# Row-wise infinity norm: fixed table of tail load widths, last 128 rows split off one per partition, and their result transposed into a single-row store

A Trainium2 kernel in Tile, reviewed for correctness before it was run.

## The reference

~~~python
import numpy as np
def setup_inputs():
    return {
        "x": np.random.randn(8192, 8192).astype(np.float32),
    }
def reference(x: np.ndarray) -> np.ndarray:
    return np.linalg.norm(x, ord=np.inf, axis=1)
import numpy as _np_drawn
_drawn = setup_inputs
def setup_inputs():
    _np_drawn.random.seed(28297910)
    return _drawn()
~~~

## The kernel before

This version passed the check below.

~~~python
from contextlib import ExitStack
import concourse.bass as bass
import concourse.tile as tile
from concourse import mybir
from concourse._compat import with_exitstack
P = 128
R = 2
RING = 3 * 16384
APART = 2048
SEMS = 5
LOAD = (1.1775e-3, 0.073)
REDUCE = (1.0417e-3, 0.060)
SPARE = 0.08
ROWS = 18
FIRST = 768
SNAP = 0.6
GRAIN = 64
IDLE = 2
def tail_loads(n_cols, big):
    slack = 0.0
    lag = REDUCE[0] * FIRST + REDUCE[1]
    loads = []
    end = ROWS * n_cols
    def take(top, bottom, most):
        nonlocal slack
        w = 0
        n = 0
        spare = SPARE if loads else 0
        while True:
            n += 1
            start = max(bottom, (top - 1) // n_cols * n_cols - (n - 1) * n_cols)
            fit = int((lag + slack - spare - REDUCE[1] * n) / REDUCE[0])
            w = max(w, min(fit, top - start) // GRAIN * GRAIN)
            if fit <= top - start or start <= bottom:
                break
        w = max(GRAIN, min(w, most, top - bottom))
        row = (top - w + n_cols - 1) // n_cols * n_cols
        if top - row >= SNAP * w or (w == most and top > row):
            w = top - row
        n = (top - 1) // n_cols - (top - w) // n_cols + 1
        slack += (LOAD[0] - REDUCE[0]) * w + LOAD[1] - REDUCE[1] * n
        loads.append((top - w, w))
        return top - w
    ends = [take(end, end - n_cols, FIRST), take(end - n_cols, end - 2 * n_cols, n_cols)]
    for top, bottom in zip(ends, (end - n_cols, 0)):
        while top > bottom:
            top = take(top, bottom, big)
    return loads[::-1]
class Pieces:
    def __init__(self, tc, ring):
        self.tc, self.nc, self.ring, self.head = tc, tc.nc, ring, 0
        self.sems = [tc.alloc_semaphore(f"loaded{i}") for i in range(SEMS)]
        self.started = self.reduced = 0
        self.last = []
    def room(self, w):
        if self.head + w > RING:
            self.head = 0
        at = self.head
        self.head += w
        return at
    def load(self, at, w, src):
        i = self.started
        self.started += 1
        ins = self.nc.sync.dma_start(out=self.ring[:, at : at + w], in_=src)
        ins.then_inc(self.sems[i % SEMS], 16)
        self.tc.no_tile_sem_insts.add(ins.ins.name)
        self.tc.declare_no_dep(ins.ins, group="loads", reason="a reduction stands in between")
        self.tc.add_to_no_dep_group("loads", ins.ins)
        if i >= SEMS:
            self.tc.add_manual_dep(
                ins.ins,
                self.last[i - SEMS].name,
                mybir.DependencyInfo(mybir.DependencyClass.Sync, mybir.DependencyReason.DATA),
                reason="the semaphore counts one load at a time",
            )
    def reduce(self, pairs):
        i = self.reduced
        self.reduced += 1
        for k, (dst, src) in enumerate(pairs):
            ins = self.nc.vector.tensor_reduce(
                out=dst,
                in_=src,
                axis=mybir.AxisListType.X,
                op=mybir.AluOpType.max,
                apply_absolute_value=True,
            )
            if k:
                self.tc.keep_in_program_order(ins)
            else:
                ins.wait_op(self.sems[i % SEMS], 16 * (i // SEMS + 1), "sem-ge")
            self.tc.declare_no_dep(ins.ins, group="loads", reason="waits on the load's semaphore")
        self.last.append(ins.ins)
        return ins
@with_exitstack
def kernel_body(
    ctx: ExitStack,
    tc: tile.TileContext,
    x: bass.AP,
    out: bass.AP,
):
    nc = tc.nc
    f32 = mybir.dt.float32
    n_rows, n_cols = x.shape
    tail = tail_loads(n_cols, R * n_cols)
    split = n_rows - ROWS * P
    n_big = split // (R * P)
    x_big = x[:split].rearrange("(p t r) m -> t p (r m)", p=P, r=R)
    x_tail = x[split:].rearrange("(p r) m -> p (r m)", p=P)
    single = ctx.enter_context(tc.tile_pool(name="single", bufs=1))
    ring = single.tile([P, RING + APART], f32)
    res_big = single.tile([P, n_big, R], f32)
    res_tail = single.tile([P, ROWS], f32)
    idle = single.tile([1, IDLE], f32)
    pieces = Pieces(tc, ring)
    for t in range(n_big):
        at = pieces.room(R * n_cols)
        pieces.load(at, R * n_cols, x_big[t])
        buf = ring[:, at : at + R * n_cols]
        pieces.reduce([(res_big[:, t, :], buf.rearrange("p (r m) -> p r m", r=R))])
    parts = []
    for i, (start, w) in enumerate(tail):
        c = 0
        while c < w:
            row = (start + c) // n_cols
            n = min(w - c, (row + 1) * n_cols - start - c)
            parts.append((row, i, c, n))
            c += n
    of_row = [[q for q in parts if q[0] == row] for row in range(ROWS)]
    spots, behind, dst = {}, {}, {}
    at = RING
    for row, own in enumerate(of_row):
        if row == ROWS - 1:
            spots[own[-1][1]] = at
            at += own[-1][3]
            for q in own[:-1]:
                dst[q] = ring[:, at : at + 1]
                at += 1
            behind[own[-1]] = len(own) - 1
            dst[own[-1]] = res_tail[:, row : row + 1]
        elif len(own) == 1:
            dst[own[0]] = res_tail[:, row : row + 1]
        else:
            some = single.tile([P, len(own)], f32, name=f"parts{row}")
            for k, q in enumerate(own):
                dst[q] = some[:, k : k + 1]
    assert at <= RING + APART and len(behind) == 1
    for i, (start, w) in enumerate(tail):
        at = spots[i] if i in spots else pieces.room(w)
        pieces.load(at, w, x_tail[:, start : start + w])
        done = pieces.reduce(
            [
                (dst[q], ring[:, at + q[2] : at + q[2] + q[3] + behind.get(q, 0)])
                for q in parts
                if q[1] == i
            ]
        )
        for row in range(ROWS - 1):
            if len(of_row[row]) > 1 and of_row[row][-1][1] == i:
                best = dst[of_row[row][0]]
                more = [dst[q] for q in of_row[row][1:]]
                while more:
                    two, more = more[:2], more[2:]
                    to = best if more else res_tail[:, row : row + 1]
                    combined = nc.gpsimd.tensor_scalar(
                        out=to,
                        in0=best,
                        scalar1=two[0],
                        scalar2=two[1] if len(two) == 2 else None,
                        op0=mybir.AluOpType.max,
                        **(dict(op1=mybir.AluOpType.max) if len(two) == 2 else {}),
                    )
                    tc.add_to_no_dep_group("combined", combined.ins)
    tc.declare_fence(done.ins, group="loads")
    for i in range(IDLE):
        tc.keep_in_program_order(nc.vector.memset(idle[:, i : i + 1], 0.0))
    early = nc.scalar.dma_start(
        out=out[:split].rearrange("(p q) -> p q", p=P), in_=res_big.rearrange("p t r -> p (t r)")
    )
    out_tail = out[split:].rearrange("(p r) -> p r", p=P)
    middle = nc.scalar.dma_start(
        out=out_tail[:, : ROWS - 2], in_=res_tail[:, : ROWS - 2]
    )
    for store in (early, middle):
        tc.add_manual_dep(
            store.ins,
            pieces.last[-3].name,
            mybir.DependencyInfo(mybir.DependencyClass.Sync, mybir.DependencyReason.DATA),
            reason="not beside the last load",
        )
    seen = nc.sync.keepalive_nop([nc.sync.lower_ap(res_tail[:, ROWS - 2 : ROWS - 1])])
    tc.keep_in_program_order(seen)
    tc.no_tile_sem_insts.add(seen.ins.name)
    tc.add_to_no_dep_group("seen", seen.ins)
    last = nc.sync.dma_start(out=out_tail[:, ROWS - 2 :], in_=res_tail[:, ROWS - 2 :])
    tc.declare_no_dep(last.ins, group="combined", reason="SyncE has waited for GpSimd")
    tc.declare_fence(last.ins, group="seen")
_INS = ['x']
_OUTS = [((8192,), 'float32')]
def kernel(**inputs):
    import numpy as _np
    import concourse.bacc as _bacc
    import concourse.tile as _tile
    from concourse import mybir as _mybir
    from concourse.bass_utils import run_bass_kernel_spmd as _run
    nc = _bacc.Bacc("TRN2", target_bir_lowering=False, num_devices=1)
    arrays, args = {}, []
    for name in _INS:
        a = _np.ascontiguousarray(inputs[name])
        if a.dtype.kind in "iu":
            a = a.astype(_np.int64)
        arrays[f"in_{name}_dram"] = a
        args.append(nc.dram_tensor(f"in_{name}_dram", a.shape, _mybir.dt.from_np(a.dtype), kind="ExternalInput").ap())
    for i, (shape, dtype) in enumerate(_OUTS):
        dt = _mybir.dt.from_np(_np.dtype(dtype))
        args.append(nc.dram_tensor(f"out_{i}_dram", shape, dt, kind="ExternalOutput").ap())
    with _tile.TileContext(nc) as tc:
        kernel_body(tc, *args)
    r = _run(nc, [arrays], core_ids=[0])
    got = tuple(r.results[0][f"out_{i}_dram"] for i in range(len(_OUTS)))
    return got[0]
~~~

## The change

The kernel streams an 8192 by 8192 fp32 matrix through an SBUF ring and takes the absolute maximum of every row. This version replaces the computed tail schedule with a fixed list of load widths. It gives the final 128 rows their own layout, one row per partition, and keeps the end of the previous row's work just before the very last load. The last results are transposed on the Vector engine into one partition, so that the closing store is one contiguous 512-byte write.

~~~diff
--- before.py
+++ after.py
@@ -7,46 +7,12 @@
 R = 2
 RING = 3 * 16384
 APART = 2048
 SEMS = 5
-LOAD = (1.1775e-3, 0.073)
-REDUCE = (1.0417e-3, 0.060)
-SPARE = 0.08
-ROWS = 18
-FIRST = 768
-SNAP = 0.6
-GRAIN = 64
+ROWS = 17
+TAIL = [11392, 15744, 14016, 12480, 11136, 9856, 8832, 7872, 6976, 6208, 5440, 4864, 4352, 3840]
+TAIL += [3456, 3008, 2688, 2432, 2112, 1856, 832, 1536, 1344, 1152, 1024, 896, 768, 704, 640]
 IDLE = 2
-def tail_loads(n_cols, big):
-    slack = 0.0
-    lag = REDUCE[0] * FIRST + REDUCE[1]
-    loads = []
-    end = ROWS * n_cols
-    def take(top, bottom, most):
-        nonlocal slack
-        w = 0
-        n = 0
-        spare = SPARE if loads else 0
-        while True:
-            n += 1
-            start = max(bottom, (top - 1) // n_cols * n_cols - (n - 1) * n_cols)
-            fit = int((lag + slack - spare - REDUCE[1] * n) / REDUCE[0])
-            w = max(w, min(fit, top - start) // GRAIN * GRAIN)
-            if fit <= top - start or start <= bottom:
-                break
-        w = max(GRAIN, min(w, most, top - bottom))
-        row = (top - w + n_cols - 1) // n_cols * n_cols
-        if top - row >= SNAP * w or (w == most and top > row):
-            w = top - row
-        n = (top - 1) // n_cols - (top - w) // n_cols + 1
-        slack += (LOAD[0] - REDUCE[0]) * w + LOAD[1] - REDUCE[1] * n
-        loads.append((top - w, w))
-        return top - w
-    ends = [take(end, end - n_cols, FIRST), take(end - n_cols, end - 2 * n_cols, n_cols)]
-    for top, bottom in zip(ends, (end - n_cols, 0)):
-        while top > bottom:
-            top = take(top, bottom, big)
-    return loads[::-1]
 class Pieces:
     def __init__(self, tc, ring):
         self.tc, self.nc, self.ring, self.head = tc, tc.nc, ring, 0
         self.sems = [tc.alloc_semaphore(f"loaded{i}") for i in range(SEMS)]
@@ -100,54 +66,71 @@
 ):
     nc = tc.nc
     f32 = mybir.dt.float32
     n_rows, n_cols = x.shape
-    tail = tail_loads(n_cols, R * n_cols)
-    split = n_rows - ROWS * P
+    assert sum(TAIL) == (ROWS + 1) * n_cols
+    split = n_rows - (ROWS + 1) * P
+    split_last = n_rows - P
     n_big = split // (R * P)
     x_big = x[:split].rearrange("(p t r) m -> t p (r m)", p=P, r=R)
-    x_tail = x[split:].rearrange("(p r) m -> p (r m)", p=P)
+    x_tail = x[split:split_last].rearrange("(p r) m -> p (r m)", p=P)
+    x_last = x[split_last:]
     single = ctx.enter_context(tc.tile_pool(name="single", bufs=1))
     ring = single.tile([P, RING + APART], f32)
     res_big = single.tile([P, n_big, R], f32)
     res_tail = single.tile([P, ROWS], f32)
+    res_last = single.tile([P, 32], f32)
+    line = single.tile([32, P], f32)
     idle = single.tile([1, IDLE], f32)
+    nc.vector.memset(res_last, 0.0)
     pieces = Pieces(tc, ring)
     for t in range(n_big):
         at = pieces.room(R * n_cols)
         pieces.load(at, R * n_cols, x_big[t])
         buf = ring[:, at : at + R * n_cols]
         pieces.reduce([(res_big[:, t, :], buf.rearrange("p (r m) -> p r m", r=R))])
     parts = []
+    last_row = ROWS * n_cols
+    tail = []
+    at = 0
+    for w in TAIL[:-2]:
+        tail.append((at, w))
+        at += w
+        if at + TAIL[-2] == last_row:
+            at = last_row
+    tail += [(last_row - TAIL[-2], TAIL[-2]), (at, TAIL[-1])]
     for i, (start, w) in enumerate(tail):
+        assert start >= last_row or start + w <= last_row
         c = 0
         while c < w:
             row = (start + c) // n_cols
             n = min(w - c, (row + 1) * n_cols - start - c)
             parts.append((row, i, c, n))
             c += n
-    of_row = [[q for q in parts if q[0] == row] for row in range(ROWS)]
+    of_row = [[q for q in parts if q[0] == row] for row in range(ROWS + 1)]
     spots, behind, dst = {}, {}, {}
     at = RING
     for row, own in enumerate(of_row):
-        if row == ROWS - 1:
+        if row >= ROWS - 1:
             spots[own[-1][1]] = at
             at += own[-1][3]
             for q in own[:-1]:
                 dst[q] = ring[:, at : at + 1]
                 at += 1
             behind[own[-1]] = len(own) - 1
-            dst[own[-1]] = res_tail[:, row : row + 1]
+            dst[own[-1]] = res_last[:, 0:1] if row == ROWS else res_tail[:, row : row + 1]
         elif len(own) == 1:
             dst[own[0]] = res_tail[:, row : row + 1]
         else:
             some = single.tile([P, len(own)], f32, name=f"parts{row}")
             for k, q in enumerate(own):
                 dst[q] = some[:, k : k + 1]
-    assert at <= RING + APART and len(behind) == 1
+    assert at <= RING + APART and len(behind) == 2
     for i, (start, w) in enumerate(tail):
         at = spots[i] if i in spots else pieces.room(w)
-        pieces.load(at, w, x_tail[:, start : start + w])
+        of_last = start - last_row
+        src = x_tail[:, start : start + w] if of_last < 0 else x_last[:, of_last : of_last + w]
+        pieces.load(at, w, src)
         done = pieces.reduce(
             [
                 (dst[q], ring[:, at + q[2] : at + q[2] + q[3] + behind.get(q, 0)])
                 for q in parts
@@ -170,31 +153,26 @@
                         **(dict(op1=mybir.AluOpType.max) if len(two) == 2 else {}),
                     )
                     tc.add_to_no_dep_group("combined", combined.ins)
     tc.declare_fence(done.ins, group="loads")
+    for q in range(P // 32):
+        own = slice(q * 32, q * 32 + 32)
+        tc.keep_in_program_order(nc.vector.transpose(out=line[:, own], in_=res_last[own, :]))
     for i in range(IDLE):
         tc.keep_in_program_order(nc.vector.memset(idle[:, i : i + 1], 0.0))
     early = nc.scalar.dma_start(
         out=out[:split].rearrange("(p q) -> p q", p=P), in_=res_big.rearrange("p t r -> p (t r)")
     )
-    out_tail = out[split:].rearrange("(p r) -> p r", p=P)
     middle = nc.scalar.dma_start(
-        out=out_tail[:, : ROWS - 2], in_=res_tail[:, : ROWS - 2]
+        out=out[split:split_last].rearrange("(p r) -> p r", p=P), in_=res_tail
     )
-    for store in (early, middle):
-        tc.add_manual_dep(
-            store.ins,
-            pieces.last[-3].name,
-            mybir.DependencyInfo(mybir.DependencyClass.Sync, mybir.DependencyReason.DATA),
-            reason="not beside the last load",
-        )
-    seen = nc.sync.keepalive_nop([nc.sync.lower_ap(res_tail[:, ROWS - 2 : ROWS - 1])])
-    tc.keep_in_program_order(seen)
-    tc.no_tile_sem_insts.add(seen.ins.name)
-    tc.add_to_no_dep_group("seen", seen.ins)
-    last = nc.sync.dma_start(out=out_tail[:, ROWS - 2 :], in_=res_tail[:, ROWS - 2 :])
-    tc.declare_no_dep(last.ins, group="combined", reason="SyncE has waited for GpSimd")
-    tc.declare_fence(last.ins, group="seen")
+    tc.add_manual_dep(
+        early.ins,
+        pieces.last[-3].name,
+        mybir.DependencyInfo(mybir.DependencyClass.Sync, mybir.DependencyReason.DATA),
+        reason="not beside the last load",
+    )
+    nc.sync.dma_start(out=out[split_last:].rearrange("(o q) -> o q", o=1), in_=line[0:1, :])
 _INS = ['x']
 _OUTS = [((8192,), 'float32')]
 def kernel(**inputs):
     import numpy as _np
~~~

## The check

The check is the build for the chip, then a run in the instruction-level simulator with its race detector on. The run must end, and the outputs must be finite and agree with the reference within bounds. The ways it can end:

A. it passes
B. a data race: two accesses to the same memory (SBUF, PSUM or DRAM) that nothing orders, a PSUM bank conflict among them
C. a semaphore race: a wait that different increments can meet, or an increment or clear that is not ordered with a wait and can change what the wait sees
D. deadlock or hang: instructions wait on each other for ever, whether the build finds the cycle, the simulator stops, or the run times out
E. NaN or inf turns up in an output or on the way
F. wrong values: finite, but they differ from the reference by more than the check allows
G. a read of memory that was never written or still holds another tile's data, or an access out of bounds
H. the build refuses the kernel: no space, an operand or instruction that the hardware rules do not allow, or a check of the builder such as low-precision accumulation
I. the chip stops the program with an error

## The review, before the run

**Tail table.** The widths sum to 147456 = 18 * 8192, so `assert sum(TAIL) == (ROWS + 1) * n_cols` holds. `last_row` is 17 * 8192 = 139264. After width 1856 the running offset is 138560, and 138560 + 704 = 139264, so the jump to `last_row` fires exactly once. The next seven widths (832 to 768) sum to 7552 and end at 146816. The appended pairs are (138560, 704) and (146816, 640), and the latter ends at 147456. Every column is covered once and no load straddles `last_row`.

**Apart region.**
- Row 16 has five parts, from loads 16 (second part), 17, 18, 19 and 27. Load 27 occupies 49152:49856 and its four partials 49856:49860.
- Row 17 has eight parts, from loads 20 to 26 and 28. Load 28 occupies 49860:50500 and its seven partials 50500:50507.
- The limit is 51200, and `len(behind) == 2` holds.
- The two widened reductions read exactly 704 + 4 and 640 + 7 columns. All are written by a load or by earlier Vector reductions, so there is no unwritten read.

**Ring reuse.** The big loads leave `head` at 32768. Tail loads start at 32768, 0, 15744, 29760, 0, 11136, and so on; the last wrap is at load 9, and load 26 ends at 47808. Each overwrite follows reductions that the dependency tracking sees, because only load-to-load and reduction-after-load edges are waived. Every load is fully consumed by its pairs, so "a reduction stands in between" stays true.

**Load semaphores.** There are 52 loads over five semaphores. Load i waits on reduction i-5 by the manual Sync dependency, and reduction i waits for `16 * (i // SEMS + 1)`. Load and reduction orders still match, since both loops follow `tail`. Loads 27 and 28 have no ring hazard, but their manual dependencies are later than those of load 26, so nothing pulls them forward. No cycle appears.

**res_last.** The memset fills all [128, 32]. The final reduction overwrites column 0, and the transposes read the rest as zeros. All three steps run on VectorE. The Trainium skill's VectorE page warns that its pipeline drain does not make a same-engine read-after-write safe. Here the `res_last` accesses are ordinary tracked ones; `declare_no_dep` on the reduction covers only the "loads" group. `keep_in_program_order` was already used on `seen`, whose purpose was a real wait for GpSimd, so it does not erase data dependencies.

**Transposes.** Each is a 32 by 32 block, the VectorE size in the same skill page. Block q reads partitions 32q to 32q+31 and writes `line[:, 32q:32q+32]`, so `line[0, 32q+i]` is `res_last[32q+i, 0]`. That is row `split_last + 32q + i`. Each has one input, so the two-input quadrant hazard does not arise. All of `line` is written before the store reads row 0.

**Stores.** They cover 0:5888, 5888:8064 and 8064:8192, which are disjoint and complete. `middle` now reads all of `res_tail`, so it needs the GpSimd combines for the rows up to 15 that have several parts and the Vector reductions for rows 0, 2, 4, 8 and 16. Both are tracked now that no store declares independence from "combined". The group remains with members and no user, which only drops a waiver. Its row map `(p r)` with r = 17 matches `x_tail`.

**Space.** The ring takes 204800 bytes per partition of about 208 KiB usable (the Trainium skill's SBUF page). The remaining bytes, about 8,000, hold `res_big`, `res_tail`, `res_last`, `line`, `idle` and at most 16 partial tiles, about 3.2 KB even at 128 bytes of padding each.

**Numerics.** Maximum of absolute values is exact in fp32, and a transpose only moves data.

**Least trusted.** The fp32 `nc.vector.transpose` from partitions 32, 64 and 96 into partition 0 is the only new instruction form. Its builder rules and its semaphore against the preceding reduction are not visible here. Both starts are multiples of 32 and the shapes are exact blocks, so a refusal is unlikely.

A 88%, B 3%, C 1%, D 1%, E 0.5%, F 2%, G 1%, H 3%, I 0.5%.

Forecast: A.

## The result

The version passed the check. It also gave the right result on a Trainium2 chip.

## Which parts matter

Each of these was run through the same check:

- the change without its part at lines 174 to 196 (from `for i in range(IDLE):`) of the kernel before: was refused by the build ("AssertionError: in_.size() = 256, out.size() = 384 in_.shape = (128, 2), out.shape = (128, 3) /   line 200, in kernel: kernel_body(tc, *args) /   line 177, in kernel_body: last = nc.sync.dma_start(out=out_tail[:, ROWS - 2 :], in_=res_tail[:, ROWS - 2 :])")

## Why

The version passed with the race detector on and gave the right result on a Trainium2 chip. The one partial run is a build refusal, so the grounds below come mostly from reading.

**Closing reduction to transposes.** This is the tightest place. The reduction of load 28 writes `res_last[:, 0:1]`, and the next Vector instruction is `nc.vector.transpose(out=line[:, own], in_=res_last[own, :])`. The reduction waives only the "loads" group, and `res_last` is an ordinary tile, so this dependency stays tracked. The emitted wait itself is not printed. A waiver that also covered `res_last` could leave a stale column 0 (not run).

**Unwritten columns.** `nc.vector.memset(res_last, 0.0)` fills the 31 columns that the transposes read but nothing else writes. Without it they would read memory never written. The store takes only `line[0:1, :]`, so whether that would stop the run or go unnoticed is not settled (not run).

**Tail table.** The offset reaches 138560 after width 1856, and 138560 + 704 = 139264 = `last_row`, so the jump is taken once. The 704 columns come back as load 27. If 64 columns were moved from width 1856 to width 832, the sum would still be 147456. The jump would be missed, though, and a load would start at 138496 with width 896 and straddle `last_row`. The new `assert start >= last_row or start + w <= last_row` would stop that build (not run).

**Partials behind loads 27 and 28.** Row 16 has four earlier partials at ring columns 49856:49860, right behind load 27 at 49152:49856. Row 17 has seven at 50500:50507, behind load 28. All are written by earlier Vector reductions. The last partial of row 17, from load 26, also has the reduction of load 27 between its write and its read. A width one too large in `behind` would reach a column outside the row's own data (not run).

**Load semaphores.** There are 52 loads over five semaphores. From load 5 on, load i waits for reduction i-5, so its semaphore stands at `16 * (i // SEMS)` when load i starts, and reduction i waits for 16 more. The order of the last loads does not alter this, because loads and reductions come from one loop over `tail`.

**Stores.** They cover 0:5888, 5888:8064 and 8064:8192. `middle` reads all 17 columns of `res_tail`, which the GpSimd combines and the Vector reductions fill. It no longer shares a tile with the last result. The store of `line` needs nothing from GpSimd, so the `seen` instruction could go.

**What the partial run decides.** The traceback puts `last` at line 177. Counting from the hunk, that fits a file with the transposes gone as well, so the run restored the whole old ending. The output view then had 18 columns per partition, and `[:, ROWS - 2 :]` took three, against two in `res_tail`. So the new layout and the new stores must go together. The old `middle` stands earlier in the code and got past that point, since both sides had 15 columns. Yet it would have paired an 18-row stride with data loaded at 17, so only `last` exposed the mismatch.

**Not settled.** No run isolates the memset, the transposes, the table or the `behind` counts. Nothing shown says whether the new widths are faster.

## On a chip

A simulator pass may leave open the same-engine read after write on `res_last`: the Trainium skill's VectorE page reports that a `[P,1]` result of `tensor_reduce` is read stale on trn2 when the next Vector instruction takes it as a per-partition scalar operand and no semaphore stands between them. The transpose reads it as a tensor input instead. Here a chip run gave the right result, which agrees with an emitted wait. One correct run does not prove every timing, and the wait itself is not shown.

## The review in hindsight

The forecast was right. The deciding work was counting the table to 138560 + 704 = 139264, listing the parts of rows 16 and 17 with their ring columns, and checking that the three stores cover the output without overlap. The review also gave "Its row map `(p r)` with r = 17 matches `x_tail`" its own check. That matters because the partial run shows that the size check catches only some mismatches there.

One step rested on less than it claimed. "`keep_in_program_order` was already used on `seen`, whose purpose was a real wait for GpSimd, so it does not erase data dependencies" argues from a SyncE instruction to Vector transposes. The kernel before also used the call on later pairs of a reduction and on the idle memsets, but none of these shows directly what it does to a tracked read after write on one engine. The review did admit, under "Least trusted", that this semaphore is not visible.

## What to carry to other kernels

When the rows per partition change, check every store view against the row stride of the load view whose results it stores. In the partial run the build refused a store of three columns from two, after an earlier store with equal column counts and the wrong stride had gone by. Where a `[P,1]` result is read by the very next Vector instruction, look for a tracked dependency, because the engine's drain does not make that read safe.
